# A change to a kernel

A Trainium2 kernel in raw Bass. Each change is traced through the code before it is run; then its result is given, and at the end why.

## The inputs

From the reference program:

~~~python
D_MODEL = 2048
BATCH = 1
SEQ = 256
DEPTH = 2
A_WIDTH = D_MODEL // 2
B_WIDTH = D_MODEL - A_WIDTH
A_GROUPS = 8
A_GROUP_DIM = A_WIDTH // A_GROUPS
CHUNK = 128
CONV_WIDTH = 3
ATTN_HEAD_DIM = 128
ATTN_HEADS = D_MODEL // ATTN_HEAD_DIM
DILATED_BRANCHES = ((128, 1), (512, 4), (2048, 16))
ATTN_BLOCK = 128
ROPE_THETA = 10000.0
FFN_DIM = 4 * D_MODEL
N_EVEN = (DEPTH + 1) // 2
N_ODD = DEPTH // 2
RMS_EPS = 1e-6
LN_EPS = 1e-5
ROPE_DIM = 64
Q_BLOCK = 128
NORM_EPS = 1e-6
NEG_INF = -1e30
DA_HEADS = 4
DA_QK_DIM = 64
DA_V_DIM = 128
DA_WIDTH = DA_HEADS * DA_V_DIM
DA_SUBLN_EPS = 1e-5
SW_HEADS = 16
SW_KV_HEADS = 2
SW_HEAD_DIM = 64
SW_WINDOW = 128
SW_WIDTH = SW_HEADS * SW_HEAD_DIM
SW_KV_WIDTH = SW_KV_HEADS * SW_HEAD_DIM
MLA_HEADS = 4
MLA_NOPE_DIM = 128
MLA_ROPE_DIM = 64
MLA_V_DIM = 128
MLA_Q_RANK = 512
MLA_KV_RANK = 512
MLA_WIDTH = MLA_HEADS * MLA_V_DIM
D_MIX = DA_WIDTH + SW_WIDTH + MLA_WIDTH
D_IN = 5952
_drawn_inputs = setup_inputs
def setup_inputs(seed=0):
    out = dict(first_inputs(seed))
    for name, value in second_inputs(seed + 1).items():
        if name != "x":
            out[name + "_2"] = value
    return out
def setup_inputs(seed=0):
    import zlib
    import numpy as np
    out = dict(_drawn_inputs(seed))
    spreads = {}
    factors = {'pre_norm_w_2': 3.189,
     'post_norm_w_2': 4.845,
     'diff_lambda_q1_2': 3.382,
     'diff_lambda_k1_2': 3.653,
     'diff_lambda_q2_2': 8.0,
     'diff_lambda_k2_2': 4.761,
     'diff_subln_w_2': 8.0,
     'sink_logits_2': 7.836,
     'mla_q_norm_w_2': 8.0,
     'mla_kv_norm_w_2': 8.0}
    for name, (base, spread) in spreads.items():
        noise = np.random.default_rng([zlib.crc32(name.encode()), seed]).standard_normal(out[name].shape)
        drawn = base * np.exp(spread * noise) if base else spread * noise
        out[name] = jnp.asarray(drawn.astype(out[name].dtype))
    for name, factor in factors.items():
        out[name] = (out[name] * factor).astype(out[name].dtype)
    return out
~~~

## The kernel

This version passes the check below. Parts that the changes do not touch are left out, as marked.

~~~python
import math
import numpy as np
import concourse.bass as bass
from concourse import mybir
from contextlib import ExitStack
F32 = mybir.dt.float32
F32R = mybir.dt.float32r
I32 = mybir.dt.int32
ACT = mybir.ActivationFunctionType
ALU = mybir.AluOpType
AXIS_X = mybir.AxisListType.X
P = 128
# ... lines 13 to 15 left out
KB = D // P
UNITS = 16
LAYERS = 2
A_BLOCKS = 8
WIDE = 4 * P
KT_WIDE = UNITS // 4
# ... lines 22 to 24 left out
FFN_QUARTERS = 4
DA_HEADS, SW_BLOCKS, MLA_HEADS = 4, 8, 4
N_MIX0 = 5 * A_BLOCKS
N_OUT = KB
N_MLP = FFN_QUARTERS * 2 * KB
# ... lines 30 to 32 left out
N_SW = 2 * SW_BLOCKS
# ... lines 34 to 43 left out
CHUNKS = C_LAYER2 + LAYERS * N_LAYER2
SECTIONS = (C_MLP0, C_QKV, C_MLP1, C_LAYER2, C_LAYER2 + N_LAYER2)
FINAL_GROUPS = KB // 4 * TB
AHEAD = 3
LOADED = CHUNKS + AHEAD
# ... lines 49 to 63 left out
Q_NORM = CONV + 3 * A_BLOCKS
# ... lines 65 to 75 left out
def build(nc, stream, x_t, columns, lambdas, w_spatial, b_spatial, positions, tables, out):
    ctx = ExitStack()
    with ctx:
# ... lines 79 to 102 left out
        spatial = branch[:, 8:12, :].rearrange("p a b -> p (a b)").rearrange("p (g t) -> p g t", g=A_BLOCKS)
        bias_s = branch[:, 12:16, :].rearrange("p a b -> p (a b)").rearrange("p (g t) -> p g t", g=A_BLOCKS)
# ... lines 105 to 170 left out
        def dyn(t, i):
            return t[:, i] if isinstance(i, int) else t[:, bass.ds(i, 1)].rearrange("p a b -> p (a b)")
        def dyn2(t, i, part):
            if isinstance(i, int):
                return t[:, i, part]
            return t[:, bass.ds(i, 1), part].rearrange("p a b -> p (a b)")
        def dyn_col(t, i):
            return t[:, i:i + 1] if isinstance(i, int) else t[:, bass.ds(i, 1)]
# ... lines 179 to 182 left out
        def at(value):
            return max(value, 0) if isinstance(value, int) else value
        block = ctx.enter_context(nc.Block())
        @block.sync
        def _(sp):
            def load(c, s):
                sp.dma_start(raw[:, s, :], stream[c] if isinstance(c, int)
                             else stream[bass.ds(c, 1)].rearrange("a p n -> (a p) n")).then_inc(landed[s], 16)
            sp.dma_start(col[:, :], columns).then_inc(sem("columns_landed"), 16)
            for i, (a, b) in enumerate(INPUT_PIECES):
                sp.dma_start(h[:, a:b, :], x_t[:, a:b, :]).then_inc(sem(f"x_landed_{i}"), 16)
                if i > 1:
                    load(i - 1, i - 1)
                for p, (a, b) in enumerate(FIRST_PIECES[:2] if i == 0 else FIRST_PIECES[2:] if i == 1 else []):
                    last = b == KT_WIDE
                    sp.dma_start(raw[:, 0, a * WIDE:b * WIDE], stream[0, :, a * WIDE:b * WIDE])\
                        .then_inc(landed[0] if last else sem(f"first_landed_{p}"), 16)
            sp.dma_start(consts[:, :], tables).then_inc(sem("tables_landed"), 16)
            sp.dma_start(spatial, w_spatial).then_inc(sem("spatial_landed"), 16)
            sp.dma_start(bias_s, b_spatial).then_inc(sem("bias_landed"), 16)
            sp.dma_start(gate[:, :].bitcast(I32), positions).then_inc(sem("positions_landed"), 16)
# ... lines 204 to 210 stand in the diff
                for s in range(4):
                    if s == 2:
                        sp.wait_ge(sem("low_passed"), m + 1)
                    else:
# ... lines 215 to 221 stand in the diff
            for c in range(LOADED - LOADED % 4, LOADED):
                sp.wait_ge(product_done, c - 3)
                load(c, c % 4)
            for i in range(FINAL_GROUPS):
                g, n = i // TB, i % TB
                sp.wait_ge(sem("token_rows_ready"), i + 1)
                sp.dma_start(out[:, n, g * 4 * P:(g + 1) * 4 * P], finished[:, n, g * 4 * P:(g + 1) * 4 * P])\
                    .then_inc(sem("out_written"), 16)
            sp.wait_ge(sem("out_written"), FINAL_GROUPS * 16)
        @block.tensor
        def _(pe):
            def high_unit(s, kt, x, bank=None):
                nc.tensor.matmul(acc[s if bank is None else bank][:, :], w_high[:, s, kt * P:(kt + 1) * P], x[:, kt, :, :],
                                 start=(kt == first_of[0]), stop=False, skip_group_check=True)
            first_of = [0]
            def low_unit(s, kt, x, stop, start=False, bank=None):
                return nc.tensor.matmul(acc[s if bank is None else bank][:, TOKENS:], w_low[:, s, kt * P:(kt + 1) * P], x[:, kt, 0, :],
                                        start=start, stop=stop, skip_group_check=True)
            def product(c, s, x, units=UNITS, hooks=None, bank=None, freed=None, order=None):
# ... lines 241 to 349 left out
            def column_sums(part, first, last):
                for n in range(TB):
                    mm = nc.tensor.matmul(extra[:, TOKENS + n:TOKENS + n + 1], part[:, n * P:(n + 1) * P],
                                          ones[:, 0:1], start=(first and n == 0), stop=last, skip_group_check=True)
# ... lines 354 to 428 left out
            def weigh(u, bank, values, o, v=None, four=None, part=(0, P), count=1):
                pe.wait_ge(sem("prob_t_ready"), u + count)
                if v is not None:
                    pe.wait_ge(sem("v_ready"), v + 1)
                if four is not None:
                    pe.wait_ge(sem("v_four_ready"), TB * four + TB)
                pe.wait_ge(sem("out_read"), at(o))
                a, b = part
                nc.tensor.matmul(head_out[a:b, 0:TOKENS], values[:, 0, a:b], prob_t[:, bank, 0:TOKENS],
                                 start=True, stop=False, skip_group_check=True)
                mm = nc.tensor.matmul(head_out[a:b, P:TOKENS], values[:, 1, a:b], prob_t[:, bank, TOKENS:COLS],
                                      start=False, stop=True, skip_group_check=True)
                mm.then_inc(sem("head_done"), 1)
            def last_products(c, m):
                for s in range(2):
                    product(c + s, s, inner)
                product_low_first(c + 2, 2, inner)
                product_last(c + 3, 3, inner, m)
# ... lines 447 to 453 stand in the diff
            def mlp_section(c0, split0, n, r, m):
                def quarter(q, first, last):
                    c = c0 + 2 * KB * q
# ... lines 457 to 475 stand in the diff
                pe.wait_ge(sem("tables_landed"), 16)
                pe.wait_ge(sem("square_added"), KB)
                column_sums(sum_sq[:, :], True, False)
                column_sums(turned[:, :], False, True).then_inc(sem("stat_done"), 1)
            for i, (a, b) in enumerate(FIRST_PIECES):
                last = b == KT_WIDE
                wide_high(0, 0, 0, xs, 0, units=range(a, b), high=None if last else (sem("first_high"), i + 1), xs_base=0)
                mm = wide_low(0, 0, 0, xs, 0, units=range(a, b), low=None if last else (sem("first_low"), i + 1))
            mm.then_inc(product_done, 1)
            for i in range(1, 4):
                wide_product(i, i, i, xs, 0, xs_base=0)
            wide_product(4, 0, 0, xs, 2)
            wide_product(5, 1, 1, xs, 2)
            wide_product(6, 2, 2, xs, 2, hooks={3: stat_of_input})
            wide_product(7, 3, 3, xs, 2, hooks={1: lambda: spread(0)})
            def mix(j):
                pe.wait_ge(sem("av_staged"), j + 1)
                pe.wait_ge(sem("mix_read"), at(j))
                for n in range(TB):
                    mm = nc.tensor.matmul(head_out[:, n * P:(n + 1) * P], v_nat[:, n, :], dyn(spatial, j),
                                          start=True, stop=True, skip_group_check=True)
                mm.then_inc(sem("mix_done"), 1)
            def gating(j, first):
                c = A_BLOCKS + 4 * j
                if first:
                    pe.wait_ge(sem("av_copied"), TB)
                product(c, 0, xs)
                if first:
                    pe.wait_ge(sem("spatial_ready"), 1)
                product(c + 1, 1, xs)
                if first:
                    pe.wait_ge(sem("av_copied"), 2 * TB)
# ... lines 508 to 514 stand in the diff
            mlp_section(C_MLP0, 16, 1, 2, 1)
            def dilated_scores(hd):
                def ready():
                    pe.wait_ge(sem("rotated"), 2 * hd + 2)
                scores(hd, hd % 2, [(q_t, k_t)], ready)
            def dilated_weigh(hd):
                weigh(hd, hd % 2, v_four[:, :, hd % 4 * P:(hd % 4 + 1) * P], hd, four=hd // 4)
            for i in range(HEADS // 4):
                c, off = C_QKV + 12 * i, 2 - 2 * (i % 2)
                before = 4 * i - 1
                if i == 0:
                    wide_first(c, 2, 4, 2 - off, 0, 0)
                else:
                    pe.wait_ge(summed, c - 2)
                    for j in range(4):
                        wide_product(c + j, j, j, xs, 2 - off)
                        if j == 0:
                            dilated_scores(before)
                            dilated_weigh(before - 1)
# ... lines 534 to 558 left out
            for l in range(LAYERS):
# ... lines 560 to 609 left out
                def window_turns(b):
                    for j in range(2):
                        turn_prob(u0 + 8 + 2 * b + j, j)
                def window_weigh(b):
                    for j in range(2):
                        a = j * (P // 2)
                        weigh(u0 + 8 + 2 * b + j, j, vw_nat, o0 + DA_HEADS + b, part=(a, a + P // 2))
                def window(i, first):
                    for g in range(2):
                        b, c = 2 * i + g, c0 + N_DA + N_KV + 4 * i + 2 * g
                        lone = first and g == 0
                        product(c, 2 * g, xs, hooks={10: last_diff_stat} if lone else None)
                        product(c + 1, 2 * g + 1, xs, hooks={13: lambda: spread(r0 + DA_HEADS)} if lone
                                else {14: lambda: window_turns(b - 1)})
                        if not lone:
                            window_weigh(b - 1)
                        def ready():
                            pe.wait_ge(sem("rotated"), rot0 + 11 + b)
                        for j in range(2):
# ... lines 629 to 635 stand in the diff
                    pe.wait_ge(sem("scale_ready"), 9 + 7 * l + i // LATENT)
                    for n in range(TB):
                        mm = nc.tensor.matmul(extra[:, TOKENS + n:TOKENS + n + 1], latent_sq[:, i % 2, n * P:(n + 1) * P],
                                              ones[:, 0:1], start=(i % LATENT == 0 and n == 0),
                                              stop=(i % LATENT == LATENT - 1), skip_group_check=True)
                    mm.then_inc(sem("latent_counted"), 1)
                c = c0 + N_DA + N_KV + N_SW
                for i in range(N_LATENT):
                    hooks = {1: {14: lambda: window_turns(SW_BLOCKS - 1)}, LATENT + 2: {4: lambda: spread(r0 + 5)}}
                    product(c + i, i % 4, xs, hooks=hooks.get(i))
                    if i == 1:
                        window_weigh(SW_BLOCKS - 1)
                    if 1 <= i <= LATENT:
                        latent_stat(i - 1)
                    if i > LATENT + 1:
                        latent_stat(i - 2)
                def latent_products(c, s, hd):
                    s2 = (s + 2) % 4
                    where = [acc[s][:, 0:TOKENS], acc[s][:, TOKENS:], acc[s2][:, 0:TOKENS], acc[s2][:, TOKENS:]]
# ... lines 655 to 730 left out
        def _(act):
# ... lines 732 to 749 left out
                    if k is not None and b == 0:
                        high(c + 4, 0)
                    act.wait_ge(sem("h_ready"), KB * (n - 1) + i + 1)
                    if k is not None and b == KB - PARTED:
                        act.wait_ge(sem("parts_done"), k + 1)
                    input_high(n, b)
                    square(h[:, b, :], squares_pre(n) + i, i, lambda: None)
                if k is None:
                    high(c + 3, 3)
            def parts_high(n):
                for to, src in ((0, h), (KB - PARTED, branch)):
                    for b in range(PARTED):
                        nc.scalar.activation(xs[:, to + b, 0, :], src[:, b, :], ACT.Copy,
                                             scale=column(G_PRE + KB * n + b)).then_inc(sem("part_high"), 1)
            def gain(m, b):
                act.wait_ge(sem("squared"), squares_post(m) + b + 1)
                nc.scalar.activation(dyn(branch, b), dyn(branch, b), ACT.Copy, scale=column(G_POST + KB * m + b))\
                    .then_inc(sem("gained"), 1)
            def out_section(c0, m, more=True, parts=None):
                def one(i, s):
                    c = c0 + 4 * i + s
                    if more or not isinstance(i, int) or not s:
                        ahead(c, s)
                    square(dyn(branch, 4 * i + s), squares_post(m) + 4 * i + s, s,
                           lambda: act.wait_ge(summed, c + 1))
                    gain(m, 4 * i + s)
                def last(b, s):
                    if more:
                        ahead(c0 + b, s)
                    square(acc[s][:, 0:TOKENS], squares_post(m) + b, s,
# ... lines 780 to 786 stand in the diff
                    parts_high(parts)
                for s in range(3):
                    one(KB // 4 - 1, s)
                last(KB - 1, 3)
            def split_high(src, b, s):
                act.wait_ge(sem("source_ready"), src + 1)
                nc.scalar.activation(dyn2(inner, b, 0), source[:, s, :], ACT.Copy).then_inc(sem("inner_high"), 1)
            def mlp_section(c0, src0, m, after_first=None):
                def quarter(q, first, last):
                    def up_four(i, first_four):
                        for s in range(4):
                            j = 4 * i + s
                            c = c0 + 2 * KB * q + j
                            if not (first_four and s == 0):
                                ahead(c, s)
# ... lines 802 to 808 stand in the diff
                        c = c0 + 2 * KB * q + KB + b
                        ahead(c, s)
                        if last:
                            square(dyn(branch, b), squares_post(m) + b, s,
                                   lambda: act.wait_ge(sem("down_added"), 3 * KB * (m // 2) + 2 * KB + b + 1))
# ... lines 814 to 820 stand in the diff
                        parts_high(m + 1)
                        for s in range(3):
                            one(KB // 4 - 1, s)
                        square(branch[:, KB - 1, :], squares_post(m) + KB - 1, 3,
                               lambda: act.wait_ge(sem("down_added"), 3 * KB * (m // 2) + 3 * KB))
                        gain(m, KB - 1)
# ... lines 827 to 833 stand in the diff
                act.wait_ge(summed, c + 1)
                act.wait_ge(sem("rot_sin"), at(rot) if free is None else free)
                exchange(y[:, s % 2, :], half, to)
            def exchange(src, half, to=swapped):
                for a in range(0, P, half):
                    b = a + half if (a // half) % 2 == 0 else a - half
                    cp = nc.scalar.activation(to[a:a + half, :], src[b:b + half, :], ACT.Copy)
                cp.then_inc(sem("swapped_ready"), 1)
            def exp_scores(u, bank, sink=None):
                act.wait_ge(sem("negmax_ready"), u + 1)
                for t, (lo, hi) in enumerate(((0, P), (P, COLS))):
                    nc.scalar.activation(prob[:, bank, lo:hi], prob[:, bank, lo:hi], ACT.Exp,
                                         bias=neg_max(bank, t), accum_out=denom(bank, t)).then_inc(sem("exp_ready"), 1)
                if sink is not None:
                    nc.scalar.activation(exp_sink(bank), neg_max(bank), ACT.Exp, bias=sink)\
                        .then_inc(sem("sink_ready"), 1)
            def copy_prob(u, bank, count=1):
                act.wait_ge(sem("prob_turned"), u + count)
# ... lines 852 to 860 left out
            for i, (a, b) in enumerate(INPUT_PIECES):
# ... lines 862 to 864 left out
                for p, (a, b) in enumerate(FIRST_PIECES[:2] if i == 0 else FIRST_PIECES[2:] if i == 1 else []):
                    last = b == KT_WIDE
                    act.wait_ge(landed[0] if last else sem(f"first_landed_{p}"), 16)
                    nc.scalar.activation(w_high[:, 0, a * WIDE:b * WIDE], raw[:, 0, a * WIDE:b * WIDE], ACT.Copy)\
                        .then_inc(high_ready if last else sem("first_high"), 1)
# ... lines 870 to 882 left out
                                         scale=root_of[:, n:n + 1]).then_inc(sem("av_copied"), 1)
            for j in range(3, 5):
                ahead(j, j % 4)
            gelu_av(0)
            for j in range(5, A_BLOCKS):
                ahead(j, j % 4)
            gelu_av(1)
            def gating(j, first):
                c = A_BLOCKS + 4 * j
                for s in range(4):
                    if s == 3:
                        act.wait_ge(sem("au_scaled"), j + 1)
                        act.wait_ge(sem("source_ready"), at(2 * j))
                        nc.scalar.activation(k_t[:, :], scaled[:, 1, :], ACT.Gelu_apprx_tanh)\
                            .then_inc(sem("au_gelu"), 1)
                    ahead(c + s, s)
                    if s == 2:
                        split_high(2 * j, A_BLOCKS + j, 0)
# ... lines 901 to 907 stand in the diff
            def tables_and_lambdas():
                for i in range(2):
                    act.wait_ge(sem("angle_ready"), i + 1)
                    nc.scalar.activation(rope2[:, i, :], rope2[:, i, :], ACT.Sin).then_inc(sem("sine_ready"), 1)
                act.wait_ge(sem("dots_ready"), 1)
                nc.scalar.activation(lam_exp, lam_dot, ACT.Exp).then_inc(sem("lam_exp_ready"), 1)
            mlp_section(C_MLP0, 16, 1, tables_and_lambdas)
            norm_input(2, C_QKV, 0)
            def head_high(hd):
                act.wait_ge(sem("head_done"), hd + 1)
                nc.scalar.activation(dyn2(inner, hd, 0), head_out[:, 0:TOKENS], ACT.Copy)\
                    .then_inc(sem("inner_high"), 1)
            def copy_four(i, bank, r, done, free, parts=None):
                act.wait_ge(product_done, done)
                act.wait_ge(sem("root_ready"), r + 1)
                act.wait_ge(sem("head_done"), free)
                for n in range(TB):
                    nc.scalar.activation(v_four[:, n, :], acc[bank + n][:, :], ACT.Copy, scale=root_of[:, n:n + 1])\
# ... lines 926 to 960 left out
            for l in range(LAYERS):
# ... lines 962 to 1003 left out
                copy_value(v0 + DA_HEADS, vw_nat)
                def window_copies(b):
                    for j in range(2):
                        copy_prob(u0 + 8 + 2 * b + j, j)
                def window(i, first):
                    for g in range(2):
                        b, c = 2 * i + g, c0 + N_DA + N_KV + 4 * i + 2 * g
                        lone = first and g == 0
                        ahead(c, 2 * g)
                        swap(rot0 + 10 + b, c, 2 * g, 32)
                        if not lone:
                            window_copies(b - 1)
                        ahead(c + 1, 2 * g + 1)
                        gate_tanh(DA_HEADS + b)
                        if lone:
                            split_high(src0 + DA_HEADS - 1, DA_HEADS - 1, 0)
                        for j in range(2):
                            exp_scores(u0 + 8 + 2 * b + j, j, sink=column(SINK + 16 * l + 8 * j + b))
# ... lines 1022 to 1028 stand in the diff
                    if i == 1:
                        window_copies(SW_BLOCKS - 1)
                    ahead(c + i, i % 4)
                    act.wait_ge(sem("latent_scaled"), N_LATENT * l + i + 1)
                    nc.scalar.activation(latent[:, i, 0, :], scaled[:, i % 2, :], ACT.Copy,
                                         scale=latent_gain(l, i)).then_inc(sem("latent_high"), 1)
                    if i > 1:
                        act.wait_ge(sem("latent_counted"), N_LATENT * l + i - 1)
                    nc.scalar.activation(latent_sq[:, i % 2, :], scaled[:, i % 2, :], ACT.Square)\
                        .then_inc(sem("latent_squared"), 1)
                    if i == 1:
                        split_high(src0 + 11, 11, 0)
                c = c + N_LATENT
                for hd in range(MLA_HEADS):
                    s = (2 * hd) % 4
                    if hd > 1:
                        split_high(src0 + 10 + hd, 10 + hd, 0)
                    if hd:
                        exp_scores(u0 + 23 + hd, (hd - 1) % 2)
# ... lines 1048 to 1068 left out
        def _(pool):
# ... lines 1070 to 1090 left out
            nc.gpsimd.affine_select(out=spatial, in_=spatial, compare_op=ALU.is_ge, fill=0.0, base=0,
                                    pattern=[[0, A_BLOCKS], [1, P]], channel_multiplier=-1)\
# ... lines 1093 to 1109 left out
        def _(dve):
# ... lines 1111 to 1190 left out
            def add_parts(i, r, k):
                dve.wait_ge(sem("root_ready"), r + 1)
                dve.wait_ge(sem("post_root_kept"), k + 1)
                V.tensor_tensor(both_roots, post_root, root_of, ALU.mult).then_inc(sem("both_roots_ready"), 1)
                dve.wait_ge(sem("both_roots_ready"), k + 1)
                dve.wait_ge(sem("parts_done"), k + 1)
                dve.wait_ge(sem("v_four_part"), TB * k + TB)
                for n, bank in enumerate(score):
                    V.scalar_tensor_tensor(out=v_four[:, n, :], in0=bank[:, :], scalar=both_roots[:, n:n + 1],
                                           in1=v_four[:, n, :], op0=ALU.mult, op1=ALU.add)\
                        .then_inc(sem("v_four_ready"), 1)
            def norm_scale(r, sd, copied):
                mean(r, D, NORM_EPS, "stat_done", sd + 1)
                scale_out(r, copied, scale_pre[:, :])
            def split_low(split, b, s):
                dve.wait_ge(sem("inner_high"), split + 1)
                V.tensor_tensor(dyn2(inner, b, 1), source[:, s, :], dyn2(inner, b, 0), ALU.subtract)\
                    .then_inc(sem("inner_ready"), 1)
            def out_section(c0, more=True, parts=None):
                def one(i, s):
                    c = c0 + 4 * i + s
# ... lines 1212 to 1218 stand in the diff
                    parts_low(*parts)
                for s in range(3):
                    one(KB // 4 - 1, s)
                if more:
                    ahead(c0 + KB - 1, 3)
            def mlp_section(c0, split0, up0, parts):
                def quarter(q, first, last):
                    def up_four(i, first_four):
                        for s in range(4):
                            j = 4 * i + s
                            c = c0 + 2 * KB * q + j
                            up = up0 + KB * q + j
                            sum_halves(c, s)
                            scale_by(scaled[:, s % 2, :], c, s, scale_pre[:, :], "up_scaled")
                            dve.wait_ge(sem("up_scaled"), up + 1)
                            V.scalar_tensor_tensor(out=source[:, s % 2, :], in0=scaled[:, s % 2, :], scalar=0.0,
                                                   in1=scaled[:, s % 2, :], op0=ALU.max, op1=ALU.mult)\
                                .then_inc(sem("source_ready"), 1)
                            if not (first_four and s == 0):
                                ahead(c, s)
# ... lines 1239 to 1245 stand in the diff
                        c = c0 + 2 * KB * q + KB + b
                        if first:
                            sum_halves(c, s, dyn(branch, b))
                        else:
                            sum_halves(c, s)
                            dve.wait_ge(summed, c + 1)
# ... lines 1252 to 1258 stand in the diff
                        parts_low(*parts)
                        for s in range(3):
                            one(KB // 4 - 1, s)
                        c = c0 + 2 * KB * q + 2 * KB - 1
                        dve.wait_ge(product_done, c + 1)
                        V.tensor_tensor(branch[:, KB - 1, :], branch[:, KB - 1, :], acc[3][:, 0:TOKENS], ALU.add)\
# ... lines 1265 to 1271 stand in the diff
                dve.wait_ge(summed, c + 1)
                V.tensor_tensor(scaled[:, 0, :], y[:, s % 2, :], table[:, 0, :], ALU.mult).then_inc(sem("rot_cos"), 1)
            def rotate(rot, cos, table, to, free):
                dve.wait_ge(sem("swapped_ready"), rot + 1)
                V.tensor_tensor(turned[:, :], swapped[:, :], table[:, 1, :], ALU.mult).then_inc(sem("rot_sin"), 1)
                dve.wait_ge(sem("rot_sin"), rot + 1)
                dve.wait_ge(sem("rot_cos"), cos + 1)
                free()
                V.tensor_tensor(to[:, :], scaled[:, 0, :], turned[:, :], ALU.add).then_inc(sem("rotated"), 1)
            def mask_max(u, bank, mask, scale, neg_sink=None):
                dve.wait_ge(sem("scores_done"), u + 1)
                dve.wait_ge(sem("prob_turned"), at(u - 1))
                V.scalar_tensor_tensor(out=prob[:, bank, :], in0=score[bank][:, 0:COLS], scalar=scale, in1=mask,
                                       op0=ALU.mult, op1=ALU.add).then_inc(sem("masked"), 1)
                dve.wait_ge(sem("masked"), u + 1)
                for t, (lo, hi) in enumerate(((0, P), (P, COLS))):
                    op = V.tensor_reduce(neg_max(bank, t), prob[:, bank, lo:hi], AXIS_X, ALU.max, negate=True)
                if neg_sink is not None:
                    op.then_inc(sem("window_maxed"), 1)
# ... lines 1291 to 1305 left out
            for i, (a, b) in enumerate(INPUT_PIECES):
                for kt in range(a, b):
                    xs_low(0, kt)
                for p, (a, b) in enumerate(FIRST_PIECES[:2] if i == 0 else FIRST_PIECES[2:] if i == 1 else []):
                    last = b == KT_WIDE
                    dve.wait_ge(*((high_ready, 1) if last else (sem("first_high"), p + 1)))
                    V.tensor_tensor(w_low[:, 0, a * WIDE:b * WIDE], raw[:, 0, a * WIDE:b * WIDE],
                                    w_high[:, 0, a * WIDE:b * WIDE], ALU.subtract)\
                        .then_inc(low_ready if last else sem("first_low"), 1)
# ... lines 1315 to 1326 left out
            V.tensor_copy(unused, minus_half[:, :]).then_inc(summed, A_BLOCKS)
# ... lines 1328 to 1331 left out
            for j in range(6, A_BLOCKS):
                ahead(j, j % 4)
            def gating(j, first):
                c = A_BLOCKS + 4 * j
# ... lines 1336 to 1338 left out
                if first:
# ... lines 1340 to 1359 left out
                for tap in (1, 2):
                    dve.wait_ge(sem("tap"), 3 * j + tap)
                    V.scalar_tensor_tensor(out=q_t[:, :], in0=conv_in[:, tap:tap + TOKENS],
                                           scalar=column(CONV + A_BLOCKS * tap + j), in1=q_t[:, :],
# ... lines 1364 to 1370 left out
                op.then_inc(sem("av_staged"), 1)
                sum_halves(c + 2, 2)
                scale_by(scaled[:, 0, :], c + 2, 2, scale_pre[:, :], "gb_scaled")
                dve.wait_ge(sem("gb_scaled"), j + 1)
                dve.wait_ge(sem("tap"), 3 * j + 3)
                V.tensor_tensor(source[:, 0, :], scaled[:, 0, :], q_t[:, :], ALU.mult).then_inc(sem("source_ready"), 1)
                ahead(c + 2, 2)
                split_low(2 * j, A_BLOCKS + j, 0)
                sum_halves(c + 3, 3)
                scale_by(scaled[:, 1, :], c + 3, 3, scale_pre[:, :], "au_scaled")
                dve.wait_ge(sem("mix_done"), j + 1)
                for n in range(TB):
                    op = V.tensor_tensor(turned[:, n * P:(n + 1) * P], head_out[:, n * P:(n + 1) * P], dyn(bias_s, j),
                                         ALU.add)
                op.then_inc(sem("mix_read"), 1)
                dve.wait_ge(sem("mix_read"), j + 1)
                dve.wait_ge(sem("au_gelu"), j + 1)
                V.tensor_tensor(source[:, 1, :], k_t[:, :], turned[:, :], ALU.mult).then_inc(sem("source_ready"), 1)
# ... lines 1389 to 1395 stand in the diff
            def link(op):
                chain[0] += 1
                op.then_inc(sem("setup"), 1)
                dve.wait_ge(sem("setup"), chain[0])
            round_to_int = 1.5 * 2.0 ** 23
            two_pi = 2 * math.pi
            pi_high = 6.28125
            pi_mid = float(np.float32(round((two_pi - pi_high) * 2 ** 22) / 2 ** 22))
            pi_low = float(np.float32(two_pi - pi_high - pi_mid))
            limit = float(np.nextafter(np.float32(math.pi), np.float32(0)))
            link(V.tensor_copy(kw_t[:, :], gate[:, :].bitcast(I32)))
            link(V.tensor_scalar(kw_t[:, :], kw_t[:, :], column(INV_FREQ), None, ALU.mult))
            for i, (turn, shift) in enumerate(((0.25, math.pi / 2), (0.0, 0.0))):
                link(V.tensor_scalar(kr_t[:, :], kw_t[:, :], 1.0 / two_pi, turn, ALU.mult, ALU.add))
                link(V.tensor_scalar(kr_t[:, :], kr_t[:, :], round_to_int, None, ALU.add))
                link(V.tensor_scalar(kr_t[:, :], kr_t[:, :], round_to_int, None, ALU.subtract))
                link(V.scalar_tensor_tensor(out=rope2[:, i, :], in0=kr_t[:, :], scalar=-pi_high, in1=kw_t[:, :],
                                            op0=ALU.mult, op1=ALU.add))
# ... lines 1414 to 1516 left out
            for l in range(LAYERS):
# ... lines 1518 to 1522 left out
                def gate_in(c, s, g):
                    if not isinstance(g, int) or g:
# ... lines 1525 to 1621 left out
                def window(i, first):
                    for g in range(2):
                        b, c = 2 * i + g, c0 + N_DA + N_KV + 4 * i + 2 * g
                        lone = first and g == 0
                        def free():
                            dve.wait_ge(sem("scores_done"), u0 + 8 + 2 * b)
                        sum_halves(c, 2 * g)
                        rotate_cos(c, 2 * g, rope_s)
                        ahead(c, 2 * g)
                        rotate(rot0 + 10 + b, cos0 + 10 + b, rope_s, q_t, free)
                        sum_halves(c + 1, 2 * g + 1)
                        gate_in(c + 1, 1, DA_HEADS + b)
                        if lone:
                            dve.wait_ge(sem("v_ready"), v0 + DA_HEADS + 1)
                            diff_finish(DA_HEADS - 1)
                        else:
                            finish(DA_HEADS + b - 1, DA_HEADS + b - 1, done0 + DA_HEADS + 2 * b)
                        gate_out(DA_HEADS + b)
                        for j in range(2):
                            mask_max(u0 + 8 + 2 * b + j, j, mask_window, 64.0 ** -0.5,
                                     neg_sink=(dyn_col(neg_sinks, 16 * l + 8 * j + b), 16 * l + 2 * b + j))
                        ahead(c + 1, 2 * g + 1)
                        for j in range(2):
# ... lines 1645 to 1651 stand in the diff
                    sum_halves(c + i, i % 4)
                    if i > 1:
                        dve.wait_ge(sem("latent_squared"), N_LATENT * l + i - 1)
                    if i < 2:
                        dve.wait_ge(sem("tanh_ready"), gate0 + 12)
                    scale_by(scaled[:, i % 2, :], c + i, i, scale_pre[:, :], "latent_scaled")
                    if i == 1:
                        finish(11, 11, done0 + DA_HEADS + 2 * SW_BLOCKS)
                    ahead(c + i, i % 4)
                    dve.wait_ge(sem("latent_high"), N_LATENT * l + i + 1)
                    dve.wait_ge(sem("latent_scaled"), N_LATENT * l + i + 1)
                    V.scalar_tensor_tensor(out=latent[:, i, 1, :], in0=scaled[:, i % 2, :], scalar=latent_gain(l, i),
                                           in1=latent[:, i, 0, :], op0=ALU.mult, op1=ALU.subtract)\
                        .then_inc(sem("latent_ready"), 1)
                    if i == 1:
                        split_low(split0 + 11, 11, 0)
                    if i == LATENT:
                        mean(r0 + 5, LATENT * P, NORM_EPS, "latent_counted", N_LATENT * l + LATENT)
                    if i == LATENT + 1:
# ... lines 1671 to 1727 left out
def weight_stream(w_in_ab, w_out_ab, w_qkv, w_o, w_up, w_down, w_in_2, w_uq_2, w_ukv_2, w_out_2):
    stream = np.zeros((LOADED, P, UNITS, P), np.float32)
# ... lines 1730 to 1733 left out
    def blocks(w, first, count=1, width=P):
        for i in range(count):
            put(w[:, first + width * i:first + width * (i + 1)])
    def wide(w, first):
        for i in range(4):
            rows = w[i * WIDE:(i + 1) * WIDE, first:first + WIDE].reshape(KT_WIDE, P, WIDE)
# ... lines 1740 to 1742 left out
    width = A_BLOCKS * P
    for first in range(width, 2 * width, WIDE):
        wide(w, first)
    for j in range(A_BLOCKS):
# ... lines 1747 to 1749 left out
    def mlp(layer):
        for q in range(FFN_QUARTERS):
# ... lines 1752 to 1762 left out
    for layer in range(LAYERS):
        w = w_in_2[layer]
        wide(w, 1024)
        for hd in range(DA_HEADS):
            for first in (0, 512, 1536):
                blocks(w, first + P * hd)
# ... lines 1769 to 1772 left out
        for b in range(SW_BLOCKS):
            for first in (2048, 3328):
                put(np.concatenate([w[:, first + half * b:first + half * (b + 1)],
                                    w[:, first + half * (8 + b):first + half * (9 + b)]], 1))
# ... lines 1777 to 1786 left out
        for b in range(SW_BLOCKS):
            for first in (512 + half * b, 512 + half * (8 + b)):
                order += list(range(first, first + half))
        order += list(range(1536, D))
        blocks(w_out_2[layer][order], 0, KB)
    return stream.reshape(LOADED, P, UNITS * P)
def per_feature(sink_logits_2, gains_pre, gains_post, conv_w, q_norm, kv_norm, subln):
# ... lines 1794 to 1798 left out
    col[:, CONV:CONV + 3 * A_BLOCKS] = conv_w[0].reshape(3 * A_BLOCKS, P).T
# ... lines 1800 to 1826 left out
def kernel(x, norm_mix_pre, norm_mix_post, norm_mlp_pre, norm_mlp_post, w_in_ab, w_spatial, b_spatial,
# ... lines 1828 to 1835 left out
    arrays = {
# ... lines 1837 to 1842 left out
        "b_spatial": np.ascontiguousarray(np.broadcast_to(b_spatial, (P, A_BLOCKS, P))),
# ... lines 1844 to 1853 left out
~~~

## The check

Each version is built for the chip and then run in the instruction-level simulator with its race detector on. The run must end, and the outputs must be finite and agree with the reference within bounds. A version can fail by a data race, a semaphore race, a deadlock, NaN or inf, wrong values, a read of memory that it has not written, or a refusal by the build. The simulator fills memory that was never written with NaN and refuses most reads of bytes that still belong to an earlier tile.

## Change 1, to the kernel above

~~~diff
--- before.py
+++ after.py
@@ -204,7 +204,7 @@
             sp.dma_start(lam_vectors, lambdas).then_inc(sem("lambdas_landed"), 16)
             group = 1
             for m, c in enumerate(SECTIONS):
-                with sp.Fori(group, c // 4) as i:
+                for i in range(group, c // 4):
                     for s in range(4):
                         sp.wait_ge(product_done, 4 * i + (s - 3))
                         load(4 * i + s, s)
@@ -215,7 +215,7 @@
                         sp.wait_ge(product_done, c + s - 3)
                     load(c + s, s)
                 group = c // 4 + 1
-            with sp.Fori(group, LOADED // 4) as i:
+            for i in range(group, LOADED // 4):
                 for s in range(4):
                     sp.wait_ge(product_done, 4 * i + (s - 3))
                     load(4 * i + s, s)
@@ -447,7 +447,7 @@
             def out_section(c0, split0, late, m, order=None, hooks=None):
                 product_early(c0, split0, late, order, hooks)
                 product(c0 + 3, 3, inner)
-                with pe.Fori(1, KB // 4 - 1) as i:
+                for i in range(1, KB // 4 - 1):
                     for s in range(4):
                         product(c0 + 4 * i + s, s, inner)
                 last_products(c0 + KB - 4, m)
@@ -457,19 +457,19 @@
                     if first:
                         product_first(c, n)
                         product(c + 3, 3, xs, hooks={STAT_AT: lambda: stat_pre(n, n), SPREAD_AT: lambda: spread(r)})
-                    with pe.Fori(int(first), KB // 4) as i:
+                    for i in range(int(first), KB // 4):
                         for s in range(4):
                             product(c + 4 * i + s, s, xs)
                     c = c + KB
                     product_early(c, split0 + KB * q, LATE)
                     product(c + 3, 3, inner)
-                    with pe.Fori(1, KB // 4 - int(last)) as i:
+                    for i in range(1, KB // 4 - int(last)):
                         for s in range(4):
                             product(c + 4 * i + s, s, inner)
                     if last:
                         last_products(c + KB - 4, m)
                 quarter(0, True, False)
-                with pe.Fori(1, FFN_QUARTERS - 1) as q:
+                for q in range(1, FFN_QUARTERS - 1):
                     quarter(q, False, False)
                 quarter(FFN_QUARTERS - 1, False, True)
             def stat_of_input():
@@ -508,7 +508,7 @@
                 product(c + 2, 2, xs)
                 product(c + 3, 3, xs, hooks={12: lambda: mix(j)})
             gating(0, True)
-            with pe.Fori(1, A_BLOCKS) as j:
+            for j in range(1, A_BLOCKS):
                 gating(j, False)
             out_section(C_OUT0, 0, 2, 0, order=[b for j in range(A_BLOCKS) for b in (A_BLOCKS + j, j)])
             stat_post(0, 1)
@@ -629,7 +629,7 @@
                             a = j * (P // 2)
                             scores(u0 + 8 + 2 * b + j, j, [(q_t[a:a + P // 2, :], kw_t[a:a + P // 2, :])], ready)
                 window(0, True)
-                with pe.Fori(1, SW_BLOCKS // 2) as i:
+                for i in range(1, SW_BLOCKS // 2):
                     window(i, False)
                 def latent_stat(i):
                     pe.wait_ge(sem("latent_squared"), 2 * LATENT * l + i + 1)
@@ -780,7 +780,7 @@
                            lambda: act.wait_ge(product_done, c0 + b + 1))
                     nc.scalar.activation(branch[:, b, :], acc[s][:, 0:TOKENS], ACT.Copy,
                                          scale=column(G_POST + KB * m + b)).then_inc(sem("gained"), 1)
-                with act.Fori(0, KB // 4 - 1) as i:
+                for i in range(0, KB // 4 - 1):
                     for s in range(4):
                         one(i, s)
                 if parts is not None:
@@ -802,7 +802,7 @@
                             split_high(src0 + KB * q + j, j, s % 2)
                     if first:
                         up_four(0, True)
-                    with act.Fori(int(first), KB // 4) as i:
+                    for i in range(int(first), KB // 4):
                         up_four(i, False)
                     def one(i, s):
                         b = 4 * i + s
@@ -814,7 +814,7 @@
                             if isinstance(b, int) and b == KB - 2:
                                 ahead(c + 1, s + 1)
                             gain(m, b)
-                    with act.Fori(0, KB // 4 - int(last)) as i:
+                    for i in range(0, KB // 4 - int(last)):
                         for s in range(4):
                             one(i, s)
                     if last:
@@ -827,7 +827,7 @@
                 quarter(0, True, False)
                 if after_first:
                     after_first()
-                with act.Fori(1, FFN_QUARTERS - 1) as q:
+                for q in range(1, FFN_QUARTERS - 1):
                     quarter(q, False, False)
                 quarter(FFN_QUARTERS - 1, False, True)
             def swap(rot, c, s, half, to=swapped, free=None):
@@ -901,7 +901,7 @@
                     if s == 3:
                         split_high(2 * j + 1, j, 1)
             gating(0, True)
-            with act.Fori(1, A_BLOCKS) as j:
+            for j in range(1, A_BLOCKS):
                 gating(j, False)
             out_section(C_OUT0, 0)
             norm_input(1, C_MLP0)
@@ -1022,7 +1022,7 @@
                         if not lone:
                             split_high(src0 + DA_HEADS + b - 1, DA_HEADS + b - 1, 0)
                 window(0, True)
-                with act.Fori(1, SW_BLOCKS // 2) as i:
+                for i in range(1, SW_BLOCKS // 2):
                     window(i, False)
                 c = c0 + N_DA + N_KV + N_SW
                 for i in range(N_LATENT):
@@ -1212,7 +1212,7 @@
                     sum_halves(c, s, dyn(branch, 4 * i + s))
                     if more or not isinstance(i, int) or not s:
                         ahead(c, s)
-                with dve.Fori(0, KB // 4 - 1) as i:
+                for i in range(0, KB // 4 - 1):
                     for s in range(4):
                         one(i, s)
                 if parts is not None:
@@ -1239,7 +1239,7 @@
                             split_low(split0 + KB * q + j, j, s % 2)
                     if first:
                         up_four(0, True)
-                    with dve.Fori(int(first), KB // 4) as i:
+                    for i in range(int(first), KB // 4):
                         up_four(i, False)
                     def one(i, s):
                         b = 4 * i + s
@@ -1252,7 +1252,7 @@
                             V.tensor_tensor(dyn(branch, b), dyn(branch, b), y[:, s % 2, :], ALU.add)\
                                 .then_inc(sem("down_added"), 1)
                         ahead(c, s)
-                    with dve.Fori(0, KB // 4 - int(last)) as i:
+                    for i in range(0, KB // 4 - int(last)):
                         for s in range(4):
                             one(i, s)
                     if last:
@@ -1265,7 +1265,7 @@
                             .then_inc(sem("down_added"), 1)
                         low_half(c + AHEAD, 2, 0)
                 quarter(0, True, False)
-                with dve.Fori(1, FFN_QUARTERS - 1) as q:
+                for q in range(1, FFN_QUARTERS - 1):
                     quarter(q, False, False)
                 quarter(FFN_QUARTERS - 1, False, True)
             def rotate_cos(c, s, table):
@@ -1389,7 +1389,7 @@
                 ahead(c + 3, 3)
                 split_low(2 * j + 1, j, 1)
             gating(0, True)
-            with dve.Fori(1, A_BLOCKS) as j:
+            for j in range(1, A_BLOCKS):
                 gating(j, False)
             dve.wait_ge(sem("positions_landed"), 16)
             chain = [0]
@@ -1645,7 +1645,7 @@
                             normalise(u0 + 8 + 2 * b + j, j, sink=16 * l + 2 * b + j)
                         split_low(split0 + DA_HEADS + b - 1, DA_HEADS + b - 1, 0)
                 window(0, True)
-                with dve.Fori(1, SW_BLOCKS // 2) as i:
+                for i in range(1, SW_BLOCKS // 2):
                     window(i, False)
                 c = c0 + N_DA + N_KV + N_SW
                 for i in range(N_LATENT):
~~~

### Trace

1. The hunks in diff order.
- Sync, two hunks: section loads and tail loads, `sp.Fori` to `range`. Touches `raw[:, s]`, `landed[s]`, `product_done`.
- PE: `out_section` middle loop; the mlp `quarter` up and down loops and the q loop; `gating`; `window`. Touches `acc`, `w_high`/`w_low` slots, `inner`, `xs`.
- ACT: `out_section`; mlp up loop, down loop, q loop; `gating`; `window`. Touches `branch`, `gained`, `squared`, the `ahead` calls.
- DVE: the same set. Touches `branch`, `summed`, `source`, the `ahead` calls.
- In every case the index changes from a register value to a Python int. Bounds are unchanged.

2. Loads.
`sp.wait_ge(product_done, 4 * i + (s - 3))` then `load(4 * i + s, s)`. With `group = 1`, the first trip i=1 gives waits 1, 2, 3, 4 and chunks 4, 5, 6, 7 in slots 0 to 3. The last trip before a section has i = c//4 − 1 and ends at chunk c − 1. The next `group = c // 4 + 1` skips the four chunks of the section head, which are issued by `load(c + s, s)`. `load` has an int branch, `stream[c] if isinstance(c, int)`, which names the same bytes. Sequence and values are as with registers. The reused name `i` is not read by the enclosing `for m, c` loop.

3. Indexing helpers.
Does an int index produce another shape? `dyn` returns `t[:, i]` for an int. The register path slices one element and merges it by rearrange, so both are two-dimensional for `branch` and `spatial`. `dyn2` gives `t[:, i, part]`, the same form. `dyn_col` keeps `i:i + 1`. `at` clamps only negatives: `at(2 * j)` for j=1 is 2, `at(u - 1)` is positive in windows. These lines close the question for addresses.

4. Closures under the Python loops.
`hooks={12: lambda: mix(j)}` binds the parameter j of `gating`, and `window_turns(b - 1)` runs inside the `product` call where b is current. In ACT `one`, c is local to each call. The waits come out with each trip's own numbers: gating j=1 has c = A_BLOCKS + 4 = 12, j=7 has c = 36.

5. The remaining question: code that tests for an int in order to tell a loop trip from an unrolled trip.
The printed tests outside the helpers are these:
- `if not isinstance(g, int) or g:` in `gate_in`.
- `if isinstance(b, int) and b == KB - 2:` in the ACT down `one`.
- `if more or not isinstance(i, int) or not s:` in both the ACT and DVE `out_section`.

6. `gate_in`: the window passes `DA_HEADS + b` with b from 2 to 7 in the loop, so g is 6 to 11, truthy. The condition holds as before.

7. ACT down `one`: KB = D // P = 16, so KB − 2 = 14, i=3, s=2. The test sits among lines that call `gain`, alongside the `if last:` square. If it sits under `last`, the loop is `range(0, 4 - 1)`, i = 0..2, b at most 11, so 14 is not met there. The indentation printed, deeper than `if last:`, supports that. It still fires only in the unrolled `one(KB // 4 - 1, s)`.

8. `out_section` on ACT and DVE.
With a register i, `not isinstance(i, int)` is true, so every loop trip calls `ahead(c, s)`. The test is false only in the unrolled last four, when `more` is false and s > 0. There, c = c0 + 12 + s. `low_half(c + AHEAD, 2, 0)` and `high(c + 3, 3)` indicate that `ahead(c, s)` prepares chunk c + 3. So s=0 prepares c0 + 15, the last chunk, and s = 1, 2, 3 would prepare chunks past the end. That is what `more=False` is for.

9. Now i is an int in the loop.
With `more=True` the condition is still true, so `out_section(C_OUT0, 0)` is unchanged. With `more=False`:
- i=0: s=0 prepares c0 + 3; s=1, 2, 3 skip c0 + 4, c0 + 5, c0 + 6.
- i=1: s=0 prepares c0 + 7; c0 + 8, 9, 10 are skipped.
- i=2: s=0 prepares c0 + 11; c0 + 12, 13, 14 are skipped.
- Unrolled: c0 + 15.
Nine chunks lose both the `w_high` and the `w_low` preparation, with their increments of `high_ready` and `low_ready`. The counts agree between ACT and DVE, so those two do not disagree with each other.

10. What does the PE do?
It still issues all sixteen products: `product_early` and `product(c0 + 3, 3, inner)`, `product(c0 + 4 * i + s, s, inner)` for i = 1, 2 and then `last_products(c0 + KB - 4, m)`. The body of `product` is left out, but `high_ready` and `low_ready` are the counters announcing split weights. If it waits for a count of c + 1, chunk c0 + 4 needs c0 + 5. After i=0 the count is c0 + 4. ACT and DVE may pass to `one(1, 0)` and prepare c0 + 7, which raises the count to c0 + 5; the PE then would multiply slot 0's old weights once. For c0 + 5 the PE needs c0 + 6. The next increment would come at i=2, s=0, after `square(... act.wait_ge(summed, c + 1))` for c0 + 5 to c0 + 7 and after `sum_halves` of those products, which have not been made. PE waits for ACT/DVE and they wait for PE. Even with any slack, nine increments are missing for good, and c0 + 15 can never be reached.

11. Is `more=False` passed?
The calls for the layer loop are left out. The parameter exists on both engines, `last` also has `if more: ahead(c0 + b, s)`, and the last layer has no following section. `LOADED = CHUNKS + AHEAD` loads three extra chunks, which would also suit an always-true `more`; that is the remaining doubt. A parameter that is never false would make the three guarded terms pointless.

12. Weighing.
All other hunks unroll to the same instructions. The int test in `out_section` drops nine preparations in the final section, and the missing increments stop the PE on every schedule. Stale weights in one product come before that, but the run would not end to compare values. The forecast is a deadlock, provided the last section passes `more=False`.

Verdict before the run: it deadlocks (chance of passing: 10 in 100).

### Result

The version deadlocked.

~~~text
DeadlockException: Deadlock detected!
simulate(): machine quiescent with 49 timeline(s) still parked — deadlock:
  core 0 I-1070: parked on SemWait { wait: SyncWait { sync_type: semaphore, id: 106, ant_name: Some("product_done"), wait_mode: sem_ge_imm, wait_value: Some(501), wait_reg: None }, receive_overhead_ns: 0 }
  core 0 I-20125: parked on SemWait { wait: SyncWait { sync_type: semaphore, id: 105, ant_name: Some("low_ready"), wait_mode: sem_ge_imm, wait_value: Some(501), wait_reg: None }, receive_overhead_ns: 29 }
~~~

## Trying a fix

Steps 8 to 11 found it: `isinstance(i, int)` now suppresses `ahead`. I-1070 wants `product_done` 501 and I-20125 `low_ready` 501, likely c0 + 5 with c0 = 496, one chunk before step 10's stop. Both engines must tell trips by `i < KB // 4 - 1`.

~~~diff
--- before.py
+++ after.py
@@ -769,5 +769,5 @@
                 def one(i, s):
                     c = c0 + 4 * i + s
-                    if more or not isinstance(i, int) or not s:
+                    if more or i < KB // 4 - 1 or not s:
                         ahead(c, s)
                     square(dyn(branch, 4 * i + s), squares_post(m) + 4 * i + s, s,
@@ -1211,5 +1211,5 @@
                     c = c0 + 4 * i + s
                     sum_halves(c, s, dyn(branch, 4 * i + s))
-                    if more or not isinstance(i, int) or not s:
+                    if more or i < KB // 4 - 1 or not s:
                         ahead(c, s)
                 for i in range(0, KB // 4 - 1):
~~~

Trips i = 0, 1, 2 call `ahead` for every s again on ACT and DVE, which restores the nine preparations; i = 3 still prepares only at s = 0. The counts become those of the register loops. A second integer test in left-out code could be hidden behind the stop. The other printed tests, in `gate_in` and the ACT down `one`, keep their meaning. A pass is expected. Chance of passing: 93 in 100.

The patched version passed the check.

The run confirms that the program ends without a race and agrees with the reference; the patched version was not run on a chip. The patch cures the fault, and the Python loops stay. "Both engines must tell trips by `i < KB // 4 - 1`" is too strong: a flag passed to `one` would also do. The two hunks were not tested apart. That `c0` is 496 rests on left-out code, and the message does not name the engine of either parked instruction.

## Why change 1 failed

The deciding rule comes from the code: a test on an index's type marks the peeled trips only while the loop's index is a register. Under `Fori` that held, so `not isinstance(i, int)` was true in each loop trip and protected these preparations. A bound on the trip number marks the same trips for either kind of unrolled call. A chip would hang too: the increments are absent from the program.

The trace in hindsight. The forecast was right. Steps 8 and 9 decided it; their nine lost chunks recount correctly.

Step 10 is false at "prepare c0 + 7, which raises the count to c0 + 5" as regards `low_ready`: DVE runs `sum_halves` of c0 + 4 before that `ahead`, and that sum likely needs the product of c0 + 4, so the count stays at c0 + 4 and the PE stops one chunk earlier than the step says. "The next increment would come at i=2, s=0" is false of `low_ready` for the same reason: it stands at i=1, s=0, itself blocked.

Step 10's "the PE then would multiply slot 0's old weights once" and step 12's "Stale weights in one product come before that" do not hold for the low half; for the high half the message and the printed code do not settle it. Step 11 rested on left-out calls; the deadlock, and the pass of the patched version with only that test changed, settle that `more` is false somewhere. Its "three guarded terms" is a miscount: the printed code has four, in `one` and `last` on ACT, and in `one` and before `ahead(c0 + KB - 1, 3)` on DVE. Step 10 also rested on the left-out body of `product`.

To carry over. When a register loop is unrolled into a Python `range`, look for every test on the index's type, such as `isinstance(i, int)`, and work out which instructions and semaphore increments it now drops or adds.
